# A change to a kernel

A Trainium2 kernel in raw Bass. Each change is traced through the code before it is run; then its result is given, and at the end why.

## The inputs

From the reference program:

~~~python
D_MODEL = 1024
BATCH = 1
SEQ = 256
DEPTH = 1
ML_HEADS = 4
ML_DQK = 128
ML_DV = 128
ML_W = ML_HEADS * ML_DQK
ML_CHUNK = 64
ML_CONV = 4
NSA_QH = 8
NSA_KVH = 2
NSA_DH = 64
NSA_GROUP = NSA_QH // NSA_KVH
NSA_W = NSA_QH * NSA_DH
NSA_KV_W = NSA_KVH * NSA_DH
CMP_BLOCK = 32
CMP_STRIDE = 16
CMP_HIDDEN = 256
SEL_BLOCK = 64
SEL_TOPN = 8
SEL_FORCE_BONUS = 1e4
WINDOW = 512
Q_BLOCK = 128
MEM_LEN = 256
MEM_HEADS = 4
MEM_DH = 128
MEM_W = MEM_HEADS * MEM_DH
N_EXPERTS = 32
TOP_K = 4
D_FF = D_MODEL
SWIGLU_ALPHA = 1.702
SWIGLU_LIMIT = 7.0
MOE_BLOCK = 256
N_BRANCH = 3
ROPE_THETA = 10000.0
EPS = 1e-6
NEG = -1e30
IN_SPLITS = (ML_W, ML_W, ML_HEADS * ML_DV, ML_HEADS * ML_DV, ML_HEADS, ML_HEADS,
             NSA_W, NSA_KV_W, NSA_KV_W, NSA_KV_W, NSA_KV_W, NSA_KV_W, NSA_KV_W, NSA_QH * 3,
             MEM_W, N_BRANCH * D_MODEL)
D_IN = sum(IN_SPLITS)
kernel_name = "hybrid_mlstm_nsa_memxattn_moe_block"
~~~

The reference program's inputs, by name, type and shape:

~~~text
x: float32 [1, 256, 1024]
mem: float32 [1, 256, 1024]
g_mix: float32 [1, 1024]
w_in: float32 [1, 1024, 6944]
ml_conv_w: float32 [1, 4, 1024]
ml_conv_b: float32 [1, 1024]
ml_b_i: float32 [1, 4]
ml_b_f: float32 [1, 4]
ml_g_out: float32 [1, 4, 128]
nsa_g_q: float32 [1, 64]
nsa_g_k: float32 [1, 3, 64]
cmp_pos_k: float32 [1, 32, 64]
cmp_w1_k: float32 [1, 32, 64, 256]
cmp_b1_k: float32 [1, 256]
cmp_w2_k: float32 [1, 256, 64]
cmp_pos_v: float32 [1, 32, 64]
cmp_w1_v: float32 [1, 32, 64, 256]
cmp_b1_v: float32 [1, 256]
cmp_w2_v: float32 [1, 256, 64]
g_mem: float32 [1, 1024]
w_mem_kv: float32 [1, 1024, 1024]
mem_g_q: float32 [1, 128]
mem_g_k: float32 [1, 128]
w_br_ml: float32 [1, 512, 1024]
w_br_nsa: float32 [1, 512, 1024]
w_br_mem: float32 [1, 512, 1024]
w_out: float32 [1, 1024, 1024]
g_ffn: float32 [1, 1024]
w_router: float32 [1, 1024, 32]
b_router: float32 [1, 32]
w_gu: float32 [1, 32, 1024, 2048]
b_gu: float32 [1, 32, 2048]
w_down: float32 [1, 32, 1024, 1024]
b_down: float32 [1, 32, 1024]
~~~

## The kernel

This version passes the check below. Parts that the changes do not touch are left out, as marked.

~~~python
from contextlib import ExitStack
import numpy as np
import concourse.bass as bass
from concourse import mybir
F32 = mybir.dt.float32
I32 = mybir.dt.int32
ALU = mybir.AluOpType
ACT = mybir.ActivationFunctionType
AX = mybir.AxisListType
P = 128
D = 1024
SEQ = 256
NT = SEQ // P
KT = D // P
NH_ML, DH_ML = 4, 128
QH, KVH, DH = 8, 2, 64
# ... lines 17 to 19 left out
NCMP = (SEQ - CMP_BLOCK) // CMP_STRIDE + 1
CONV = 4
NE, TOPK = 32, 4
SLOT_TOK = 32
ITEMS = NE + SEQ * TOPK // SLOT_TOK
PAIRS = ITEMS // 2
# ... lines 26 to 28 left out
AT_ORDER, AT_PACK, AT_LAST = NE, 2 * NE, 2 * NE + PAIRS
# ... lines 30 to 37 left out
SLOT = 4096
NSLOTS = 12
CHUNKS = [("mk", "mk1"), ("mv", "mv1"), ("mq", "mq1"), ("qk0", "qk1"), ("qk1", "qk3"), ("v", "v1"),
# ... lines 41 to 43 left out
          ("wo0", "wo01"), ("wo1", "wo11")]
SLOT_OF = {name: n % NSLOT for n, (name, _) in enumerate(CHUNKS)}
CHUNK_NO = {name: n for n, (name, _) in enumerate(CHUNKS)}
TRUNK_TURNS = [sum(slot == n for slot in SLOT_OF.values()) for n in range(NSLOT)]
FILLER = {0: [("pl00", -1), ("pl01", -1)], 1: [("pl10", -1)], 2: [("pl11", -1), ("bgn00", 0)], 3: [("bgn00", 1)],
# ... lines 49 to 55 stand in the diff
    jobs += ["mP0", "mP1", "ms2", "ms3", "nq0", "mo0", "mP2", "mP3", "nq1", "mo1", "ngate"]
    jobs += ["ST0", "MB0", "bgm00", "ST1", "MB1", "num0", "bgm01", "ST2", "MB2", "num1",
             "bgm10", "ST3", "MB3", "num2", "bgm11", "num3"]
    jobs += ["kcvc", "nkv0", "nkv1", "nqT0", "nqT1", "hmlT0", "hmlT1", "hk", "hv"]
    jobs += ["bgl00", "hkT", "hvT", "bgl01", "nkT0", "nkT1", "kc", "vc", "bgl10", "kcT", "bgl11"]
    jobs += ["sA0", "sB0", "sA1", "sB1"]
    jobs += [f"pm{x}" for x in four]
    for h in range(QH):
        jobs += [f"tA{h}", f"tB{h}"]
        if h % 2 == 0 and h + 2 < QH:
            jobs += [f"sA{h + 2}", f"sB{h + 2}", f"sA{h + 3}", f"sB{h + 3}"]
        jobs += [job for job, half in FILLER[h] if half < 1]
        if h % 2 == 1:
            jobs += [f"nv{h // 2}"]
    jobs += [f"pn{x}" for x in four]
    jobs += ["wo00", "wo01", "wo10"]
    return jobs
# ... lines 73 to 75 left out
TAIL = ["lT", "lg", "count", "rank", "first", "rT", "it", "itw"]
# ... lines 77 to 88 left out
def const_table():
# ... lines 90 to 117 left out
    half = DH // 2
    inv = np.power(10000.0, (-np.arange(half, dtype=np.float32) / np.float32(half)).astype(np.float64))
# ... lines 120 to 137 left out
CONST, CPART = const_table()
FIRST = CPART["mhalf"][0], CPART["slots"][0]
LATE = CPART["mask256"][0]
KEPT = CPART["ident"][0] - LATE
# ... lines 142 to 147 stand in the diff
            return ctx.enter_context(nc.sbuf_tensor(name, list(shape), dt))
        sems = {}
        def S(name):
            if name not in sems:
                sems[name] = ctx.enter_context(nc.semaphore(name))
            return sems[name]
        pieces = [("sp_", 3712), (None, 512), ("x_sb", 2048), ("ring", NSLOT * SLOT), ("qk", 2048), ("vo", 2056),
                  ("cp", 8 * (SEQ + 3)), ("nqr", 1024), ("nkv", NT * 512), ("bg1", 2048), ("bg0", 2048), ("mT", 2048),
                  ("uT", 2048), ("kcv", 158), ("vcol", 8 + VROWS), ("bcg", 288), ("st", 176),
                  ("gsb", NT * 24), ("bif", 2), ("wr", KT * NE)]
        spare = SLOT_LAST + SLOT - sum(n for _, n in pieces) - KEPT
        assert spare >= 0
        pieces += [(None, spare), ("cst", CONST.shape[1] - LATE), ("gcol", KT)]
# ... lines 161 to 166 left out
        kcv, vcol, bcg, st, cst, gcol = [where[x] for x in ("kcv", "vcol", "bcg", "st", "cst", "gcol")]
        qk = qk.rearrange("p (j t) -> p j t", j=8)
        ring = where["ring"].rearrange("p (s n) -> p s n", n=SLOT)
        slots_at = [LOOP_SP + SLOT * (n + 1) for n in range(10)] + [LOOP_SP, SLOT_LAST]
        slot = [mem[:, a:a + SLOT] for a in slots_at]
        uT = where["uT"].rearrange("p (k t) -> p k t", k=KT)
# ... lines 173 to 175 left out
        wr = where["wr"].rearrange("p (k n) -> p k n", k=KT)
# ... lines 177 to 183 left out
        idx = sb("idx", 1, AT_LAST + 1, dt=I32)
        banks = [ctx.enter_context(nc.psum_tensor(f"bank{i}", [P, 512], F32)) for i in range(NB)]
        bank_full = [S(f"bank_full{i}") for i in range(NB)]
        bank_free = [S(f"bank_free{i}") for i in range(NB)]
        w_full = [S(f"w_full{i}") for i in range(NSLOTS)]
# ... lines 189 to 197 left out
        def was_read(eng, job):
            eng.wait_ge(bank_free[BANK[job]], TURN[job] + 1)
        def mid(ap, n):
            return ap.unsqueeze(1).to_broadcast([ap.shape[0], n, ap.shape[1]])
        def last(ap, n):
            return ap.unsqueeze(2).to_broadcast([ap.shape[0], ap.shape[1], n])
# ... lines 204 to 207 left out
        memT = mT[:, :].rearrange("p (k t) -> p k t", k=KT)
        mergedT = mT[:, :].rearrange("p (k t) -> p k t", k=KT)
        mkv = sc[:, :].rearrange("p (i d) -> p i d", i=NT)
        pre = cp[:, :].rearrange("p (j t) -> p j t", j=8)
        x2 = sc[:, :].rearrange("p (i d) -> p i d", i=NT)
# ... lines 213 to 218 left out
        wgw = bg0[:, 128:384].rearrange("p (k n) -> p k n", k=KT)
# ... lines 220 to 255 left out
        Gm = sp_[:, 0:128].rearrange("p (i g n) -> p i g n", i=NT, g=2)
        STs = sp_[:, 128:384]
        xgT, xg_next = [sp_[:, 384 + 512 * n:896 + 512 * n].rearrange("p (c n) -> p c n", c=KT) for n in range(2)]
        gt, ut, sg = [sp_[:, 1408 + 256 * n:1664 + 256 * n] for n in range(3)]
        Gw = ut.rearrange("p (i g n) -> p i g n", i=NT, g=2)
        ar, actT = sg, gt
# ... lines 262 to 283 left out
        half, whole = route[0:32, 932:933], route[0:32, 934:935]
# ... lines 285 to 288 left out
        first, end = ends[:, 0:1], ends[:, 1:2]
        before = route[0:1, 752:752 + NE]
# ... lines 291 to 296 left out
        BG, BX, BH = banks[4], banks[5], [banks[6], banks[7]]
# ... lines 298 to 300 left out
        w_gu, b_gu, w_dn = A["w_gu"][0], A["b_gu"][0], A["w_down"][0]
        block = ctx.enter_context(nc.Block())
        def slot_no(q, odd):
            return q if not odd else NSLOT + q if q < 4 else 6 + q
        def load_chunk(sp, e, q, odd):
            if q < 4:
                n, src = 2, w_gu[e].rearrange("(p c) n -> p c n", p=P)[:, 2 * q:2 * q + 2, :]
            else:
                n, src = 4, w_dn[e].rearrange("(p r) n -> p r n", p=P)[:, 4 * (q - 4):4 * (q - 4) + 4, :]
            n_slot = slot_no(q, odd)
            sp.dma_start(slot[n_slot].rearrange("p (c n) -> p c n", c=n), src).then_inc(w_full[n_slot], 16)
        def strips(a):
            return a[0:P:32, :]
        def lines(a):
            return a.rearrange("a (n p) -> (a n) p", p=P)
        vec_rows = [(lines(A["g_mix"]), 0, 8), (A["ml_conv_w"][0].rearrange("j (n p) -> (j n) p", p=P), 8, 32),
                    (lines(A["ml_conv_b"]), 40, 8), (lines(A["cmp_b1_k"]), 48, 2), (lines(A["cmp_b1_v"]), 50, 2),
# ... lines 318 to 330 stand in the diff
                "mk": cols(w_mkv, 0), "mv": cols(w_mkv, 512), "mq": cols(w_in, C_MQ),
                "qk0": cols(w_in, 0), "qk1": cols(w_in, 512), "v": cols(w_in, C_V), "o": cols(w_in, C_O),
                "nq": cols(w_in, C_NQ), "nkv": cols(w_in, C_NKV), "kcvc": cols(w_in, C_KCVC, 256),
                "w1k": A["cmp_w1_k"][0].rearrange("(m l) d f -> (l d) m f", l=2),
# ... lines 335 to 339 left out
            for b, name in enumerate(("bgl", "bgn", "bgm")):
                for h in range(2):
                    src[f"{name}{h}"] = cols(w_in, C_BR + D * b + 512 * h)
            def everywhere(dst, a):
                sp.dma_start(dst, a.partition_broadcast(P)).then_inc(S("bc_in"), 16)
            for n, (name, _) in enumerate(CHUNKS):
                s = src[name]
                if n >= NSLOT:
# ... lines 348 to 357 stand in the diff
                    continue
                sp.dma_start(dst, s).then_inc(w_full[n % NSLOT], 16)
                if n == 1:
                    for args in vec_rows:
# ... lines 362 to 364 left out
                    sp.dma_start(gcol, A["g_ffn"][0].rearrange("(p c) -> p c", c=KT)).then_inc(S("gcol_in"), 16)
# ... lines 366 to 378 left out
            load_chunk(sp, 1, 0, True)
            for q in (5, 0, 1):
                arrived(sp, ("bgn01", "bgn11", None, None, None, "pl11")[q])
                load_chunk(sp, 0, q, False)
            arrived(sp, "nv3")
            load_chunk(sp, 1, 1, True)
            arrived(sp, "pn11")
            load_chunk(sp, 0, 2, False)
# ... lines 387 to 392 left out
            load_chunk(sp, 1, 2, True)
            for q in (3, 4):
                arrived(sp, f"wo{q - 3}1")
                load_chunk(sp, 0, q, False)
            arrived(sp, "lT")
            load_chunk(sp, 1, 3, True)
            arrived(sp, "rank")
            sp.wait_ge(S("x2_ready"), 2)
# ... lines 401 to 407 stand in the diff
                    sp.wait_ge(S("gu_done"), f * 4 + (q + 1))
                    load_chunk(sp, ahead, q, not odd)
                    if q == 2:
                        sp.wait_ge(S("brow_used"), f + 1)
                        sp.dma_start(strips(brow[not odd]),
# ... lines 413 to 423 stand in the diff
            sp.wait_ge(S("out_done"), 16 * 2 * NT)
        @block.gpsimd
        def _(pool):
            powers = [0]
# ... lines 428 to 448 left out
        def _(pe):
# ... lines 450 to 456 left out
            def done(mm, job):
                mm.then_inc(bank_full[BANK[job]], 1)
            def chunk(name):
                n = CHUNK_NO[name]
                pe.wait_ge(w_full[n % NSLOT], 16 * (n // NSLOT + 1))
                return ring[:, n % NSLOT, :]
            def transposes(job, parts):
# ... lines 464 to 466 left out
                done(mm, job)
            def tiles(a):
                return [a[:, k, :] for k in range(KT)]
            def natural(jobs, w, n, src=tiles(uT), kt=KT, c0=0):
                for i, job in jobs:
                    b = begin(job)
                    for k in range(kt):
                        mm = nc.tensor.matmul(b[:, 0:n], src[k][:, P * i:P * i + P], w[:, k, c0:c0 + n],
                                              start=k == 0, stop=k == kt - 1)
                    done(mm, job)
            def slot3(name, kt, n):
                return chunk(name)[:, 0:kt * n].rearrange("p (k n) -> p k n", k=kt)
            pe.wait_ge(S("warm_zero"), 1)
            for _ in range(4):
                nc.tensor.matmul(banks[NB - 1][:, 0:256], mq[:, 0:P], mq[:, 0:256], start=True, stop=True)
# ... lines 482 to 506 stand in the diff
            for i in range(NT):
                pe.wait_ge(S("x_norm"), i + 1)
                for h in range(2):
                    transposes(f"uT{i}{h}", [(P * k, un[:, i, P * (4 * h + k):P * (4 * h + k) + P]) for k in range(4)])
            pe.wait_ge(S("cst_in"), 32)
            natural([(i, f"mv{i}") for i in range(NT)], slot3("mv", KT, 512), 512, src=tiles(memT))
            for x in ("00", "01", "10", "11"):
                was_read(pe, f"uT{x}")
            natural([(i, f"mq{i}") for i in range(NT)], slot3("mq", KT, 512), 512)
            for n in range(4):
                w = slot3(f"qk{n // 2}", KT, 512)
                b = begin(f"qk{n}")
                for j in range(2):
                    c0 = 256 * (n % 2) + P * j
                    for k in range(KT):
                        mm = nc.tensor.matmul(b[:, 256 * j:256 * j + 256], w[:, k, c0:c0 + P], uT[:, k, :],
                                              start=k == 0, stop=k == KT - 1)
                done(mm, f"qk{n}")
# ... lines 525 to 527 left out
            natural([(i, f"v{i}") for i in range(NT)], slot3("v", KT, 512), 512)
            pe.wait_ge(S("small_in"), 16 * 4)
            b = begin("gw")
            for k in range(KT):
                g = k % 4
                mm = nc.tensor.matmul(b[32 * g:32 * g + 32, 0:SEQ], wgw[:, k, :], uT[:, k, :], start=k < 4, stop=k >= 4)
            done(mm, "gw")
# ... lines 535 to 541 left out
            done(mm, "gif")
# ... lines 543 to 545 left out
            def mem_scores(h):
# ... lines 547 to 550 left out
                done(mm, f"ms{h}")
            def mem_turn(h):
                pe.wait_ge(S("memP"), h + 1)
                transposes(f"mP{h}", [(256 * m + P * i, Pm[h % 2][:, i, P * m:P * m + P]) for m in range(2) for i in range(NT)])
            def mem_out(pair):
# ... lines 556 to 562 left out
                done(mm, f"mo{pair}")
            mem_scores(0)
            mem_scores(1)
            natural([(i, f"o{i}") for i in range(NT)], slot3("o", KT, 512), 512)
# ... lines 567 to 569 left out
            mem_turn(0)
            mem_turn(1)
            mem_scores(2)
            mem_scores(3)
            natural([(0, "nq0")], slot3("nq", KT, 512), 512)
            mem_out(0)
            mem_turn(2)
            mem_turn(3)
            natural([(1, "nq1")], slot3("nq", KT, 512), 512)
# ... lines 579 to 582 left out
            done(mm, "ngate")
            def ml_scores(h):
# ... lines 585 to 587 left out
                done(mm, f"ST{h}")
                b = begin(f"MB{h}")
                mm = nc.tensor.matmul(b[:, 0:256], ident[0:4, h:h + 1].to_broadcast([4, P]), r_M, start=True, stop=True)
                done(mm, f"MB{h}")
            def ml_out(h):
# ... lines 593 to 598 left out
                done(mm, f"num{h}")
            def turned(job, w, c0, src, kt):
                b = begin(job)
                for j in range(2):
                    for k in range(kt):
                        mm = nc.tensor.matmul(b[:, 256 * j:256 * j + 256], w[:, k, c0 + P * j:c0 + P * j + P], src[k],
                                              start=k == 0, stop=k == kt - 1)
                done(mm, job)
            def bgate(name, hh, j):
                turned(f"{name}{hh}{j}", slot3(f"{name}{hh}", KT, 512), 256 * j, tiles(uT), KT)
# ... lines 609 to 624 left out
            w = slot3("kcvc", KT, 256)
            b = begin("kcvc")
            for j in range(2):
                for k in range(KT):
                    mm = nc.tensor.matmul(b[:, 256 * j:256 * j + 256], w[:, k, P * j:P * j + P], uT[:, k, :],
                                          start=k == 0, stop=k == KT - 1)
            done(mm, "kcvc")
            natural([(i, f"nkv{i}") for i in range(NT)], slot3("nkv", KT, 512), 512)
# ... lines 633 to 638 left out
            for n, (name, job) in enumerate((("w1k", "hk"), ("w1v", "hv"))):
# ... lines 640 to 646 left out
                done(mm, job)
            bgate("bgl", 0, 0)
            for n, job in enumerate(("hk", "hv")):
# ... lines 650 to 653 left out
                done(mm, job + "T")
# ... lines 655 to 664 left out
            done(mm, "kc")
# ... lines 666 to 671 left out
            done(mm, "vc")
# ... lines 673 to 678 left out
            def nsa_scores(h0):
                j, g = h0 // 2, h0 // GROUP
                two = (0, 1)
                late, early = [], []
                for u in two:
                    late.append(begin(f"sA{h0 + u}"))
                    early.append(begin(f"sB{h0 + u}"))
                rows = [slice(DH * u, DH * u + DH) for u in two]
                for br in range(2):
                    for u in two:
                        mm = nc.tensor.matmul(late[u][:, 256 * br:256 * br + 256], qT[rows[u], j, P:SEQ],
                                              kT[rows[u], 2 * br + g, :], start=True, stop=True)
                        if br == 1:
                            done(mm, f"sA{h0 + u}")
                for br in range(2):
                    for u in two:
                        nc.tensor.matmul(early[u][:, P * br:P * br + P], qT[rows[u], j, 0:P],
                                         kT[rows[u], 2 * br + g, 0:P], start=True, stop=True)
                for i in range(NT):
                    o = 256 + NCMP * i
                    for u in two:
                        mm = nc.tensor.matmul(early[u][:, o:o + NCMP], qT[rows[u], j, P * i:P * i + P],
                                              kcT[rows[u], NCMP * g:NCMP * g + NCMP], start=True, stop=True)
                        if i == NT - 1:
                            done(mm, f"sB{h0 + u}")
# ... lines 704 to 711 left out
            def nsa_out(h):
# ... lines 713 to 719 left out
                o = [b[DH * (hh % 2):DH * (hh % 2) + DH, :] for hh in pair]
                t = [PTn[hh % 2] for hh in pair]
# ... lines 722 to 729 left out
                done(mm, f"nv{h // 2}")
            def project(name, wname, hT):
                w = slot3(wname, 4, D)
                for hh in range(2):
                    for j in range(2):
                        turned(f"{name}{hh}{j}", w, 512 * hh + 256 * j, hT, 4)
# ... lines 736 to 742 left out
            def filler(job, half):
                hh, j = int(job[3 - (half < 0)]), int(job[-1])
                if half < 0:
                    turned(job, slot3("wbl", 4, D), 512 * hh + 256 * j, hT_ml, 4)
                    return
                if half == 0:
                    gate_bank[job] = begin(job)
                w = slot3(f"bgn{hh}", KT, 512)
                b, c0 = gate_bank[job], 256 * j + P * half
                for k in range(KT):
                    mm = nc.tensor.matmul(b[:, 256 * half:256 * half + 256], w[:, k, c0:c0 + P], uT[:, k, :],
                                          start=k == 0, stop=k == KT - 1)
                if half == 1:
                    done(mm, job)
            for h in range(QH):
# ... lines 758 to 760 left out
                for job, half in FILLER[h]:
                    filler(job, half)
                nsa_out(h)
            w = slot3("wbn", 4, D)
            for hh in range(2):
                for j in range(2):
                    job = f"pn{hh}{j}"
                    b = begin(job)
                    for u in range(2):
                        c0 = 512 * hh + 256 * j + P * u
# ... lines 771 to 774 left out
                    done(mm, job)
            mg = tiles(mergedT)
            def wo(hh, i):
                w = slot3(f"wo{hh}", KT, 512)
                b = begin(f"wo{hh}{i}")
                for k in range(KT):
                    pe.wait_ge(S("merged"), 5 + k // 2)
                    mm = nc.tensor.matmul(b[:, :], mg[k][:, P * i:P * i + P], w[:, k, :], start=k == 0, stop=k == KT - 1)
                done(mm, f"wo{hh}{i}")
# ... lines 784 to 796 left out
            for k in range(KT):
# ... lines 798 to 801 left out
            done(mm, "lT")
# ... lines 803 to 806 left out
            done(mm, "lg")
            for name in ("pn00", "pn01", "pn10", "pn11", "wo00", "wo01", "wo10", "wo11"):
                was_read(pe, name)
            def keep_x1(i, hh):
                nc.tensor.matmul(ACC[i][hh][:, :], ident, x_sb[:, i, 512 * hh:512 * hh + 512],
                                 start=True, stop=False, skip_group_check=True)
            def add_b_down():
                for g in range(4):
                    nc.tensor.matmul(ACC[g // 2][g % 2][:, :], wTs[32 * g:32 * g + 32, 0:P], b_dn[32 * g:32 * g + 32, :],
                                     start=False, stop=False, skip_group_check=True)
            def warm(b, n, a=cst[:, KEPT:KEPT + 320]):
                for _ in range(n):
                    nc.tensor.matmul(b[:, 0:a.shape[1]], ident, a, start=True, stop=True, skip_group_check=True)
            for i in range(NT):
                for hh in range(2):
                    keep_x1(i, hh)
# ... lines 823 to 834 left out
            done(mm, "count")
# ... lines 836 to 838 left out
            done(nc.tensor.matmul(b[:, NE:2 * NE], C("strict"), sel[:, 1, :], start=False, stop=True), "rank")
# ... lines 840 to 842 left out
            b = begin("first")
            done(nc.tensor.matmul(b[0:NE, 0:2 * NE + 1], nit.to_broadcast([NE, NE]), AA, start=True, stop=True), "first")
# ... lines 845 to 850 left out
            done(nc.tensor.matmul(b[0:NE, 384:512], w_it[:, 1, 0:NE], ident, start=True, stop=True), "rT")
# ... lines 852 to 862 left out
            done(mm, "it")
# ... lines 864 to 866 left out
            for name in ("rank", "first"):
                was_read(pe, name)
            def item_weights():
                b = begin("itw")
                for i in range(NT):
                    mm = nc.tensor.matmul(b[:, ITEMS * i:ITEMS * i + ITEMS], wTs[0:NE, P * i:P * i + P], Eit,
                                          start=True, stop=True)
# ... lines 874 to 898 stand in the diff
                        mm = nc.tensor.matmul(ACC[t][hh][:, :], STs[0:64, P * t:P * t + P],
                                              y_sb[0:64, 512 * hh:512 * hh + 512], start=False, stop=False, skip_group_check=True)
                mm.then_inc(S("left_scattered"), 1)
            def right_scatter(pairs):
                pe.wait_ge(S("y_evac"), pairs * 2)
                pe.wait_ge(S("weights_low"), 1)
                pe.wait_ge(S("last_y"), 1)
                for t in range(NT):
                    for hh, r in ((0, slice(64, P)), (1, slice(0, 64))):
                        mm = nc.tensor.matmul(ACC[t][hh][:, :], STs[r, P * t:P * t + P],
                                              y_sb[r, 512 * hh:512 * hh + 512], start=False, stop=True, skip_group_check=True)
                        mm.then_inc(S("sum_ready"), 1)
            def bias(n, row):
                for s in range(4):
                    p = 32 * s
                    mm = nc.tensor.matmul(BH[n][p:p + 32, :], ones[p:p + 1, 0:32], brow[row][p:p + 1, :],
                                          start=False, stop=False, skip_group_check=True)
# ... lines 916 to 918 left out
            def landed(q, e, odd):
                n_slot = slot_no(q, odd)
                pe.wait_ge(w_full[n_slot], e * 8 + (8 if odd else 16 * (trunk_turns(n_slot) + 1)))
                return slot[n_slot]
            def up(q, e, n, odd):
                w = landed(q, e, odd).rearrange("p (c n) -> p c n", c=2)
                for c in range(2):
                    k = 2 * q + c
                    if k == 5:
                        pe.wait_ge(brow_in[odd], e * 8 + (8 if odd else 16))
                    for s in range(4):
                        mm = nc.tensor.matmul(BH[n][32 * s:32 * s + 32, :], xgT[:, k, 32 * n:32 * n + 32],
                                              w[:, c, 512 * s:512 * s + 512], start=k == 0, stop=k == KT - 1,
                                              skip_group_check=True)
                mm.then_inc(S("gu_done"), 1)
            def turn_weights(j):
                pe.wait_ge(S("Gw_ready"), j + 1)
                for t in range(NT):
                    mm = nc.tensor.transpose(BX[:, 256 + P * t:256 + P * t + P], Gw[:, t].rearrange("p g n -> p (g n)"), ident)
                mm.then_inc(S("st_full"), 1)
            def down(d, e, odd):
                w = landed(4 + d, e, odd).rearrange("p (r n) -> p r n", r=4)
                for r in range(4):
                    o, two = 32 * (4 * d + r), r % 2
                    for hh in range(2):
                        mm = nc.tensor.matmul(BG[64 * hh + 32 * two:64 * hh + 32 * two + 32, :], actT[:, o:o + 32],
# ... lines 945 to 950 stand in the diff
                with pe.Else():
                    work(0)
            def pair(j, first=False):
                pack = pe.value_load(idx[0:1, bass.ds(j + AT_PACK, 1)], min_val=0, max_val=NE ** 3 - 1)
                left, right, before = pack & 31, (pack >> 5) & 31, pack >> 10
                i = j * 2
                def two_up(e, n):
                    def work(odd):
                        up(0, e, n, odd)
                        up(1, e, n, odd)
                    either(e, work)
                def third_up(e, n):
                    def work(odd):
                        up(2, e, n, odd)
                        bias(n, odd)
                    either(e, work)
                if not first:
                    pe.wait_ge(S("x_live"), j * 2 + 1)
                    two_up(left, 0)
                    pe.wait_ge(S("act_turned"), i)
                    pe.wait_ge(S("y_evac"), i - 1)
                    either(before, lambda odd: down(0, before, odd))
                pe.wait_ge(S("x_live"), j * 2 + 2)
                third_up(left, 0)
# ... lines 975 to 993 stand in the diff
            gather_half(0, 0)
            item_weights()
            pe.wait_ge(S("x_live"), 1)
            up(0, 0, 0, 0)
            was_read(pe, "itw")
            gather_half(0, 1)
            up(1, 0, 0, 0)
            pe.wait_ge(S("idx_ready"), 1)
            last_pair = pe.value_load(idx[0:1, AT_LAST:], min_val=NE // 2 - 1, max_val=PAIRS - 1)
            was_read(pe, "it")
# ... lines 1004 to 1018 stand in the diff
        def _(act):
            def copy(job, dst, src):
                arrived(act, job)
                read(nc.scalar.activation(dst, src, ACT.Copy), job)
            act.dma_start(gvec, lines(A["g_mem"])).then_inc(S("gvec_in"), 16)
            for i in range(NT):
                act.wait_ge(mem_in[i], 16)
# ... lines 1026 to 1033 left out
            def copy_and_square(job, dst, sq):
                arrived(act, job)
                nc.scalar.activation(dst, bank(job)[:, :], ACT.Copy)
                read(nc.scalar.activation(sq, bank(job)[:, :], ACT.Square), job)
            for x in ("10", "11"):
                arrived(act, f"memT{x}")
            act.wait_ge(S("rstd_done"), NT)
            for i in range(NT):
                job, r = f"mk{i}", st[:, 8 + i:9 + i]
# ... lines 1043 to 1102 left out
            def gate(name, dst, hh, j):
                job = f"{name}{hh}{j}"
                arrived(act, job)
                o = 1024 * hh + 512 * j
                read(nc.scalar.activation(dst[:, o:o + 512], bank(job)[:, :], ACT.Sigmoid), job)
# ... lines 1108 to 1197 left out
            def keep_normed(i):
                act.wait_ge(S("rstd_done"), 17 + i)
                nc.scalar.activation(x2[:, i, :].rearrange("p (c d) -> p d c", c=KT), x_sb[:, i, :].rearrange("p (d c) -> p d c", c=KT),
# ... lines 1201 to 1209 left out
            keep_normed(1)
            arrived(act, "rT")
            nc.scalar.activation(rTs, bank("rT")[0:NE, 0:256], ACT.Copy).then_inc(S("ranks_turned"), 1)
            copy("rT", wTs, bank("rT")[:, 256:512])
# ... lines 1214 to 1220 stand in the diff
                    ins = nc.scalar.activation(y_sb[64 * n:64 * n + 64, 512:1024], BG[64:P, :], ACT.Copy)
                ins.then_inc(S("y_evac"), 1)
            def weights(j):
                act.wait_ge(S("st_full"), j + 1)
                nc.scalar.activation(STs, BX[:, 256:512], ACT.Copy).then_inc(S("st_evac"), 1)
            def pair(j, first=False):
# ... lines 1227 to 1234 stand in the diff
            pair(0, first=True)
            with act.Fori(1, last_pair + 1) as j:
                pair(j)
            act.wait_ge(S("left_scattered"), 1)
            nc.scalar.activation(STs[0:64, :], STs[64:P, :], ACT.Copy).then_inc(S("weights_low"), 1)
            results(last_pair * 2 + 1, 1, last=True)
            for i in range(NT):
                act.wait_ge(S("sum_ready"), 2 * i + 2)
                nc.scalar.activation(x2[:, i, 512:1024], ACC[i][1][:, :], ACT.Copy).then_inc(S("right_out"), 1)
                act.wait_ge(S("right_out"), i + 1)
                act.dma_start(out_t[:, i, 512:1024], x2[:, i, 512:1024]).then_inc(S("out_done"), 16)
        @block.vector
        def _(dve):
# ... lines 1248 to 1256 left out
            def rstd(dst, src, n):
                step(V.tensor_scalar(dst, src, 1.0 / n, EPS, ALU.mult, ALU.add), "mean_ready")
# ... lines 1259 to 1262 left out
            def turned_in(name, dst, g0):
                for i in range(NT):
                    for h in range(2):
                        job = f"{name}{i}{h}"
                        arrived(dve, job)
                        read(V.tensor_tensor(dst[:, 4 * h:4 * h + 4, P * i:P * i + P],
                                             bank(job)[:, :].rearrange("p (k t) -> p k t", k=4),
                                             last(vcol[:, g0 + 4 * h:g0 + 4 * h + 4], P), ALU.mult), job)
            arrived(dve, "vecT")
            step_read(V.tensor_copy(vcol[:, 0:8], bank("vecT")[:, 0:8]), "vecT")
            turned_in("memT", memT, 0)
# ... lines 1274 to 1289 left out
            def head_norm(x, ss, g, hd, sq, nh):
                step(V.tensor_reduce(ss, sq, AX.X, ALU.add))
                rstd(ss, ss, hd)
                step(V.tensor_tensor(x, x, last(ss, hd), ALU.mult))
                return V.tensor_tensor(x, x, mid(g, nh), ALU.mult)
            for name, x, sq, g, o in (("mk", mkv[:, :, 0:512], sqA, g_mk, 16), ("mq", mqn, sqB, g_mq, 24)):
# ... lines 1296 to 1332 left out
            def mem_norm(h):
# ... lines 1334 to 1336 left out
                step(V.tensor_tensor(Pm[h % 2], Pm[h % 2], last(c, 256), ALU.mult), "memP")
# ... lines 1338 to 1348 left out
            def rope(dst, src, cos, sin, nh):
                pr = src.shape[0]
# ... lines 1351 to 1353 left out
                lo, hi = src[:, :, 0:32], src[:, :, 32:64]
                V.tensor_tensor(a, lo, c, ALU.mult)
                step(V.tensor_tensor(b, hi, s, ALU.mult))
                for d in dst:
# ... lines 1358 to 1361 left out
                for d in dst:
# ... lines 1363 to 1395 left out
            for i in range(NT):
                ins = V.tensor_tensor(hml[:, i], num[:, :, i, 0:P], last(st[:, 160 + 4 * i:164 + 4 * i], P), ALU.mult)
# ... lines 1398 to 1402 left out
            step(V.tensor_tensor(hv, hv, last(st[:, 168:176], P), ALU.mult))
# ... lines 1404 to 1409 left out
            for n in range(2):
                for g in range(2):
                    src = k2[:, n, g, :]
                    src = bass.AP(src.tensor, src.offset, [list(src.ap[0]), [2, 16], [16, NCMP]])
                    pos = last(vcol[:, 60 + 16 * n:76 + 16 * n], NCMP)
                    step(V.tensor_tensor(blk[:, n, :, NCMP * g:NCMP * g + NCMP], src, pos, ALU.add), "blk_ready")
# ... lines 1416 to 1435 left out
            def merge(name, gates, first, parts=range(4)):
                for n in parts:
# ... lines 1438 to 1440 left out
                    if first:
# ... lines 1442 to 1464 left out
            def nsa_weights(h):
# ... lines 1466 to 1477 left out
                V.tensor_tensor(s1, s1, last(st[:, o + 4:o + 6], 256), ALU.mult)
                V.tensor_tensor(s0, s0, last(st[:, o + 1:o + 3], P), ALU.mult)
# ... lines 1480 to 1499 left out
            def x1_part(hh, i):
                job = f"wo{hh}{i}"
                arrived(dve, job)
                xs = x_sb[:, i, 512 * hh:512 * hh + 512]
                step_read(V.tensor_tensor(xs, xs, bank(job)[:, :], ALU.add), job)
            for hh, i in ((0, 0), (0, 1), (1, 0)):
                x1_part(hh, i)
            for h in range(2):
                if h == 1:
                    x1_part(1, 1)
                for i in range(NT):
                    job = f"xT{i}{h}"
                    arrived(dve, job)
                    read(V.tensor_tensor(uT[:, 4 * h:4 * h + 4, P * i:P * i + P],
                                         bank(job)[:, :].rearrange("p (k t) -> p k t", k=4),
                                         last(vcol[:, 92 + 4 * h:96 + 4 * h], P), ALU.mult), job)
# ... lines 1516 to 1544 left out
            step(V.tensor_tensor(wts, wts, last(st[:, 122:124], NE), ALU.mult), "wts_ready")
# ... lines 1546 to 1565 left out
            arrived(dve, "first")
            total = bank("first")[0:NE, 2 * NE:2 * NE + 1]
            V.tensor_scalar(half, total, 0.5, None, ALU.mult)
            step(V.tensor_scalar(whole, total, 0.5, WHOLE, ALU.mult, ALU.add))
            step(V.scalar_tensor_tensor(out=pad, in0=whole, scalar=-WHOLE, in1=half, op0=ALU.add, op1=ALU.not_equal))
            V.scalar_tensor_tensor(out=pairs, in0=pad, scalar=0.5, in1=half, op0=ALU.mult, op1=ALU.add)
            step_read(V.scalar_tensor_tensor(out=starts, in0=C("later")[0:NE, :], scalar=pad, in1=bank("first")[0:NE, 0:2 * NE],
                                             op0=ALU.min, op1=ALU.add), "first")
# ... lines 1574 to 1576 left out
            step(V.tensor_scalar(Eit, k, first, None, ALU.is_ge))
            V.tensor_scalar(Ait, k, first, -float(SLOT_TOK), ALU.subtract, ALU.mult)
# ... lines 1579 to 1582 left out
            V.tensor_copy(idx[0:1, AT_LAST:], nlast)
            step(V.tensor_copy(idx[0:1, 0:NE], before))
            arrived(dve, "it")
            step(V.tensor_copy(rank_it[:, :, 0:ITEMS], bank("it")[:, 0:2 * ITEMS].rearrange("p (i k) -> p i k", i=2)))
            def of_pair(table, j, n):
                return table[:, :, bass.ds(j * 2, 2)].unsqueeze(3).to_broadcast([P, NT, 2, n])
            def slots(n):
                return C("slots")[:, 0:n].unsqueeze(1).unsqueeze(1).to_broadcast([P, NT, 2, n])
            def onehot(j):
                V.tensor_tensor(Gm, slots(32), of_pair(rank_it, j, 32), ALU.is_equal).then_inc(S("G_ready"), 1)
# ... lines 1593 to 1598 left out
            step(V.tensor_tensor(packs, seat_row, mid(C("pack")[0:1, :], PAIRS), ALU.mult))
            step(V.tensor_reduce(packed, packs, AX.X, ALU.add))
            step(V.scalar_tensor_tensor(out=packed[:, 1:], in0=seat_row[:, 0:PAIRS - 1, 1], scalar=float(NE * NE), in1=packed[:, 1:],
                                        op0=ALU.mult, op1=ALU.add))
            step_read(V.tensor_copy(idx[0:1, AT_ORDER:AT_ORDER + NE], bank("it")[0:1, 3 * ITEMS:3 * ITEMS + NE]), "it")
# ... lines 1604 to 1611 stand in the diff
                h = BH[n][:, :].rearrange("p (f two) -> p f two", two=2)
                g, u = gt, ut
                V.tensor_scalar(g, h[:, :, 0], LIMIT, None, ALU.min).then_inc(S("g_clip"), 1)
                V.tensor_scalar(u, h[:, :, 1], -LIMIT, LIMIT, ALU.max, ALU.min).then_inc(S("u_clip"), 1)
                if live:
                    go_live(1)
# ... lines 1618 to 1621 left out
                V.scalar_tensor_tensor(out=ar.rearrange("p (r f) -> p f r", r=8), in0=u.rearrange("p (f r) -> p f r", r=8), scalar=1.0,
                                       in1=g.rearrange("p (f r) -> p f r", r=8), op0=ALU.add, op1=ALU.mult).then_inc(S("act_ready"), 1)
                dve.wait_ge(S("act_ready"), i + 1)
                V.transpose(actT, ar).then_inc(S("act_turned"), 1)
            def pair(j, first=False, final=False):
# ... lines 1627 to 1635 stand in the diff
                if not final:
                    dve.wait_ge(S("g_evac"), j * 2 + 2)
                    dve.wait_ge(S("gu_done"), j * 8 + 6)
                    go_live(0)
                activate(j * 2 + 1, 1, live=not final)
# ... lines 1641 to 1651 stand in the diff
                pair(j)
            pair(last_pair, final=True)
            dve.wait_ge(S("down_done"), last_pair * 4 + 4)
            V.tensor_copy(y_sb[0:64, 512:1024], BG[64:P, :]).then_inc(S("last_y"), 1)
            for i in range(NT):
                dve.wait_ge(S("sum_ready"), 2 * i + 1)
                V.tensor_copy(x2[:, i, 0:512], ACC[i][0][:, :]).then_inc(S("left_out"), 1)
# ... lines 1659 to 1662 left out
def kernel(**inputs):
# ... lines 1664 to 1667 left out
    for name in _INS:
        a = np.ascontiguousarray(inputs[name])
        arrays[f"in_{name}"] = a
        A[name] = nc.dram_tensor(f"in_{name}", a.shape, mybir.dt.from_np(a.dtype), kind="ExternalInput").ap()
# ... lines 1672 to 1676 left out
    return r.results[0]["out"]
~~~

## The check

Each version is built for the chip and then run in the instruction-level simulator with its race detector on. The run must end, and the outputs must be finite and agree with the reference within bounds. A version can fail by a data race, a semaphore race, a deadlock, NaN or inf, wrong values, a read of memory that it has not written, or a refusal by the build. The simulator fills memory that was never written with NaN and refuses most reads of bytes that still belong to an earlier tile.

## Change 1, to the kernel above

~~~diff
--- before.py
+++ after.py
@@ -49,7 +49,7 @@
           4: [("bgn01", 0), ("bgn01", 1)], 5: [("bgn10", 0)], 6: [("bgn10", 1), ("bgn11", 0)], 7: [("bgn11", 1)]}
 def job_order():
     four = [f"{a}{b}" for a in range(2) for b in range(2)]
-    jobs = ["vecT"] + [f"memT{x}" for x in four] + ["mk0", "mk1"]
+    jobs = ["vecT", "memT00", "memT01", "mk0", "mk1", "memT10", "memT11"]
     jobs += ["vec2T"] + [f"uT{x}" for x in four]
     jobs += ["mv0", "mv1", "mq0", "mq1", "qk0", "qk1", "qk2", "qk3"]
     jobs += ["mkT0", "mkT1", "v0", "v1", "gw", "mqT0", "mqT1", "gif", "ms0", "ms1", "o0", "o1", "gT"]
@@ -142,6 +142,7 @@
 VROWS = 92
 LOOP_SP = 2176
 SLOT_LAST = LOOP_SP + 11 * SLOT
+SLOT_ODD_LAST = 11
 def hybrid_layer(nc, A, const, out):
     with ExitStack() as ctx:
         def sb(name, *shape, dt=F32):
@@ -318,13 +319,15 @@
                     (A["cmp_pos_k"][0].rearrange("(m l) d -> m (l d)", l=2), 52, 16),
                     (A["cmp_pos_v"][0].rearrange("(m l) d -> m (l d)", l=2), 68, 16), (lines(A["g_ffn"]), 84, 8)]
         mem_in = (S("mem_in0"), S("mem_in1"))
+        mk_in = (S("mk_quarter0"), S("mk_quarter1"), S("mk_quarter2"), w_full[0])
         def load_rows(eng, a, r, n):
             eng.dma_start(vec[r:r + n, :], a).then_inc(S("vec_in"), 16)
         @block.sync
         def _(sp):
             sp.dma_start(cst[:, FIRST[0] - LATE:FIRST[1] - LATE], const[:, FIRST[0]:FIRST[1]]).then_inc(S("first_in"), 16)
-            for i in range(NT):
+            def mem_rows(i):
                 sp.dma_start(memn[:, i, :], A["mem"][0][P * i:P * i + P, :]).then_inc(mem_in[i], 16)
+            mem_rows(0)
             def cols(a, c0, n=512):
                 return a[:, c0:c0 + n].rearrange("(c p) n -> p c n", p=P)
             src = {
@@ -348,10 +351,16 @@
                     arrived(sp, CHUNKS[n - NSLOT][1])
                 dst = ring[:, n % NSLOT, 0:s.shape[1] * s.shape[2]].rearrange("p (c n) -> p c n", c=s.shape[1])
                 if n == 0:
-                    sp.dma_start(dst[:, 0:4, :], s[:, 0:4, :]).then_inc(S("mk_half"), 16)
+                    def quarter(n):
+                        sp.dma_start(dst[:, 2 * n:2 * n + 2, :], s[:, 2 * n:2 * n + 2, :]).then_inc(mk_in[n], 16)
+                    quarter(0)
+                    mem_rows(1)
+                    quarter(1)
                     sp.wait_ge(mem_in[0], 16)
-                    sp.dma_start(dst[:, 4:8, :], s[:, 4:8, :]).then_inc(w_full[0], 16)
-                    sp.wait_ge(S("mk_half"), 16)
+                    quarter(2)
+                    sp.wait_ge(mem_in[1], 16)
+                    quarter(3)
+                    sp.wait_ge(mk_in[1], 16)
                     for i in range(NT):
                         sp.dma_start(x_sb[:, i, :], A["x"][0][P * i:P * i + P, :]).then_inc(S(f"x_in{i}"), 16)
                     sp.wait_ge(w_full[0], 16)
@@ -401,7 +410,7 @@
             load_chunk(sp, 1, 4, True)
             sp.wait_ge(S("wts_ready"), 1)
             load_chunk(sp, 1, 5, True)
-            def load_round(n, odd):
+            def load_round(n, odd, final=False):
                 f = sp.value_load(idx[0:1, bass.ds(n, 1)], min_val=0, max_val=ITEMS - 1)
                 ahead = sp.value_load(idx[0:1, bass.ds(n + (AT_ORDER + 1), 1)], min_val=0, max_val=NE - 1)
                 for q in range(4):
@@ -413,11 +422,19 @@
                                      b_gu[bass.ds(ahead, 1), :].rearrange("o (s n) -> (o s) n", s=4)).then_inc(brow_in[not odd], 16)
                 for q in (4, 5):
                     sp.wait_ge(S("down_done"), f * 2 + (q - 3))
-                    load_chunk(sp, ahead, q, not odd)
+                    if q == 5 and final:
+                        for h, sem in ((0, w_full[SLOT_ODD_LAST]), (1, S("last_half"))):
+                            o = SLOT // 2 * h
+                            src = w_dn[ahead].rearrange("(p r) n -> p (r n)", p=P)[:, SLOT + o:SLOT + o + SLOT // 2]
+                            sp.dma_start(slot[SLOT_ODD_LAST][:, o:o + SLOT // 2], src).then_inc(sem, 16)
+                    else:
+                        load_chunk(sp, ahead, q, not odd)
             sp.wait_ge(S("idx_ready"), 1)
-            with sp.Fori(0, NE // 2 - 1) as r:
+            with sp.Fori(0, NE // 2 - 2) as r:
                 load_round(r * 2 + 1, True)
                 load_round(r * 2 + 2, False)
+            load_round(NE - 3, True)
+            load_round(NE - 2, False, final=True)
             for i in range(NT):
                 sp.wait_ge(S("left_out"), i + 1)
                 sp.dma_start(out_t[:, i, 0:512], x2[:, i, 0:512]).then_inc(S("out_done"), 16)
@@ -482,25 +499,26 @@
             pe.wait_ge(S("first_in"), 16)
             pe.wait_ge(S("gvec_in"), 16)
             transposes("vecT", [(0, gvec)])
-            for i in range(NT):
+            def mem_turn(i):
                 pe.wait_ge(mem_in[i], 16)
                 for h in range(2):
                     transposes(f"memT{i}{h}", [(P * k, memn[:, i, P * (4 * h + k):P * (4 * h + k) + P]) for k in range(4)])
+            mem_turn(0)
             w = ring[:, 0, :].rearrange("p (k n) -> p k n", k=KT)
             both = [begin("mk0"), begin("mk1")]
-            for half in range(2):
+            def mk_part(n, i):
+                was_read(pe, f"memT{i}{n // 2}")
+                pe.wait_ge(mk_in[n], 16)
+                for k in range(2 * n, 2 * n + 2):
+                    mm = nc.tensor.matmul(both[i][:, :], memT[:, k, P * i:P * i + P], w[:, k, :], start=k == 0, stop=k == KT - 1)
+                if n == 3:
+                    done(mm, f"mk{i}")
+            mk_part(0, 0)
+            mem_turn(1)
+            mk_part(0, 1)
+            for n in range(1, 4):
                 for i in range(NT):
-                    was_read(pe, f"memT{i}{half}")
-                if half == 0:
-                    pe.wait_ge(S("mk_half"), 16)
-                else:
-                    pe.wait_ge(w_full[0], 16)
-                for k in range(4 * half, 4 * half + 4):
-                    for i in range(NT):
-                        mm = nc.tensor.matmul(both[i][:, :], memT[:, k, P * i:P * i + P], w[:, k, :],
-                                              start=k == 0, stop=k == KT - 1)
-                        if k == KT - 1:
-                            done(mm, f"mk{i}")
+                    mk_part(n, i)
             pe.wait_ge(S("vec_in"), 16 * len(vec_rows))
             b = begin("vec2T")
             done(nc.tensor.transpose(b[:, 0:VROWS], vec, ident[0:VROWS, 0:VROWS]), "vec2T")
@@ -874,25 +892,33 @@
                 done(mm, "itw")
                 assert at[0] == len(JOBS)
             def gather_half(j, half):
-                b = (BX, BG)[half]
                 for c in range(4):
                     for t in range(NT):
-                        o = P * (4 * half + c)
-                        mm = nc.tensor.matmul(b[:, 64 * c:64 * c + 64], x2[:, t, o:o + P],
+                        o, a = P * (4 * half + c), 256 * half + 64 * c
+                        mm = nc.tensor.matmul(BX[:, a:a + 64], x2[:, t, o:o + P],
                                               Gm[:, t].rearrange("p g n -> p (g n)"), start=t == 0, stop=t == NT - 1)
                 mm.then_inc(S("g_full"), 1)
-            def gather(j, y_before=None):
+            def gather(j):
                 pe.wait_ge(S("G_ready"), j + 1)
-                gather_half(j, 0)
-                if y_before is not None:
-                    pe.wait_ge(S("y_evac"), y_before)
-                gather_half(j, 1)
+                for half in range(2):
+                    gather_half(j, half)
             def scatter():
                 for t in range(NT):
                     for hh in range(2):
                         mm = nc.tensor.matmul(ACC[t][hh][:, :], STs[:, P * t:P * t + P],
                                               y_sb[:, 512 * hh:512 * hh + 512], start=False, stop=False, skip_group_check=True)
                 mm.then_inc(S("scattered"), 1)
+            def last_down():
+                down(0, NE - 1, 1)
+                w = landed(5, NE - 1, 1).rearrange("p (r n) -> p r n", r=4)
+                for r in range(4):
+                    if r == 2:
+                        pe.wait_ge(S("last_half"), 16)
+                    o, two = 32 * (4 + r), r % 2
+                    for hh in range(2):
+                        mm = nc.tensor.matmul(BG[64 * hh + 32 * two:64 * hh + 32 * two + 32, :], actT[:, o:o + 32],
+                                              w[:, r, 512 * hh:512 * hh + 512], start=False, stop=r >= 2, skip_group_check=True)
+                mm.then_inc(S("down_done"), 1)
             def left_scatter():
                 for t in range(NT):
                     for hh in range(2):
@@ -945,6 +971,9 @@
                                               w[:, r, 512 * hh:512 * hh + 512],
                                               start=d == 0 and r < 2, stop=d == 1 and r >= 2, skip_group_check=True)
                 mm.then_inc(S("down_done"), 1)
+            def both_down(e, odd):
+                for d in range(2):
+                    down(d, e, odd)
             def either(seat_no, work):
                 with pe.If((seat_no & 1) > 0):
                     work(1)
@@ -975,19 +1004,19 @@
                 if not first:
                     either(before, lambda odd: down(1, before, odd))
                 either(left, lambda odd: up(3, left, 0, odd))
-                if first:
-                    gather(1)
-                else:
-                    gather(j + 1, i)
+                if not first:
                     pe.wait_ge(S("st_evac"), j)
+                gather(j + 1)
+                pe.wait_ge(S("act_turned"), i + 1)
+                if not first:
+                    pe.wait_ge(S("y_evac"), i)
+                either(left, lambda odd: both_down(left, odd))
+                if not first:
                     scatter()
                 two_up(right, 1)
+                pe.wait_ge(S("g_evac"), i + 2)
                 turn_weights(j)
-                pe.wait_ge(S("act_turned"), i + 1)
-                pe.wait_ge(S("g_evac"), i + 2)
-                either(left, lambda odd: down(0, left, odd))
                 third_up(right, 1)
-                either(left, lambda odd: down(1, left, odd))
                 either(right, lambda odd: up(3, right, 1, odd))
             pe.wait_ge(S("x2_ready"), 2)
             pe.wait_ge(S("G_ready"), 1)
@@ -1004,15 +1033,11 @@
             pair(0, first=True)
             with pe.Fori(1, last_pair + 1) as j:
                 pair(j)
-            last_seat = (pe.value_load(idx[0:1, bass.ds(last_pair + AT_PACK, 1)], min_val=0, max_val=NE ** 3 - 1) >> 5) & 31
             pe.wait_ge(S("y_evac"), last_pair * 2 + 1)
             pe.wait_ge(S("st_evac"), last_pair + 1)
             left_scatter()
             pe.wait_ge(S("act_turned"), last_pair * 2 + 2)
-            def last_down(odd):
-                down(0, last_seat, odd)
-                down(1, last_seat, odd)
-            either(last_seat, last_down)
+            last_down()
             warm(BH[0], 1, x2[:, 0, 0:128])
             right_scatter(last_pair + 1)
         @block.scalar
@@ -1214,7 +1239,9 @@
             def gates(i):
                 act.wait_ge(S("g_clip"), i + 1)
                 nc.scalar.activation(sg, gt, ACT.Sigmoid, scale=ALPHA).then_inc(S("g_sig"), 1)
-            def results(i, n, last=False):
+            def results(i, n, scattered=None, last=False):
+                if scattered is not None:
+                    act.wait_ge(S("scattered"), scattered)
                 act.wait_ge(S("down_done"), i * 2 + 2)
                 ins = nc.scalar.activation(y_sb[64 * n:64 * n + 64, 0:512], BG[0:64, :], ACT.Copy)
                 if not last:
@@ -1227,8 +1254,8 @@
                 if not first:
                     results(j * 2 - 1, 1)
                 gates(j * 2)
+                results(j * 2, 0, None if first else j)
                 weights(j)
-                results(j * 2, 0)
                 gates(j * 2 + 1)
             act.wait_ge(S("idx_ready"), 1)
             last_pair = act.value_load(idx[0:1, AT_LAST:], min_val=NE // 2 - 1, max_val=PAIRS - 1)
@@ -1604,8 +1631,8 @@
             step(V.tensor_copy(idx[0:1, AT_PACK:AT_PACK + PAIRS], packed), "idx_ready")
             def go_live(half):
                 V.tensor_copy(xgT[:, 4 * half:4 * half + 4, :], xg_next[:, 4 * half:4 * half + 4, :]).then_inc(S("x_live"), 1)
-            def gathered(dst, half, b, sem):
-                V.tensor_tensor(dst[:, 4 * half:4 * half + 4, :], b[:, 0:256].rearrange("p (c n) -> p c n", c=4),
+            def gathered(dst, half, sem):
+                V.tensor_tensor(dst[:, 4 * half:4 * half + 4, :], BX[:, 256 * half:256 * half + 256].rearrange("p (c n) -> p c n", c=4),
                                 last(gcol[:, 4 * half:4 * half + 4], 64), ALU.mult).then_inc(sem, 1)
             def activate(i, n, live=False):
                 dve.wait_ge(S("gu_done"), i * 4 + 4)
@@ -1627,9 +1654,9 @@
                 activate(j * 2, 0)
                 if not first:
                     dve.wait_ge(S("st_full"), j)
-                for half, b in ((0, BX), (1, BG)):
+                for half in range(2):
                     dve.wait_ge(S("g_full"), j * 2 + (half + 3))
-                    gathered(xg_next, half, b, S("g_evac"))
+                    gathered(xg_next, half, S("g_evac"))
                 if not final:
                     onehot(j + 2)
                 weighted(j)
@@ -1641,11 +1668,11 @@
             dve.wait_ge(S("gcol_in"), 16)
             last_pair = dve.value_load(idx[0:1, AT_LAST:], min_val=NE // 2 - 1, max_val=PAIRS - 1)
             dve.wait_ge(S("g_full"), 1)
-            gathered(xgT, 0, BX, S("x_live"))
+            gathered(xgT, 0, S("x_live"))
             arrived(dve, "itw")
             step_read(V.tensor_copy(w_it[:, :, :], bank("itw")[:, 0:2 * ITEMS].rearrange("p (i k) -> p i k", i=2)), "itw")
             dve.wait_ge(S("g_full"), 2)
-            gathered(xgT, 1, BG, S("x_live"))
+            gathered(xgT, 1, S("x_live"))
             onehot(1)
             pair(0, first=True)
             with dve.Fori(1, last_pair) as j:
~~~

### Trace

**1. Diff inventory.**
- `jobs`: `mk0`, `mk1` move ahead of `memT10`, `memT11`.
- `SLOT_ODD_LAST = 11`; `mk_in` holds three new semaphores plus `w_full[0]`.
- Sync: mem rows and mk quarters are interleaved.
- `load_round`: `final` splits chunk 5 into two DMAs, on `w_full[11]` and `last_half`. The loop loses one trip, and two rounds are peeled.
- PE trunk: `mk_part` works by quarter.
- `gather_half`: both halves go to BX, columns 0:256 and 256:512.
- `last_down` uses fixed seat 31; `both_down` is new; `pair` is reordered.
- ACT: `results` waits on `scattered` and now precedes `weights`.
- DVE: `gathered` reads BX for both halves.

**2. Trunk order.** Does PE begin jobs in list order? It runs `vecT`, `mem_turn(0)` (memT00, memT01), `begin("mk0")`, `begin("mk1")`, then `mem_turn(1)`. That matches the new list. The seven jobs precede `vec2T`, and `banks[7]` exists. NB itself is in an unseen line. The later `def mem_turn(h)` rebinds the name only after these calls.

**3. Quarter data.** `mk_part(n, i)` reads k = 2n and 2n+1, waits `memT{i}{n // 2}`, and waits 16 on `mk_in[n]`. Quarter 3 adds 16 to `w_full[0]`, once as before, so later totals stand. `mk1` is done last (n=3, i=1), and the slot's reload waits on it. DVE reads memT00 first, needing nothing from mk, so the interleaved `mem_turn(1)` makes no cycle. The sync waits on `mem_in` depend only on DMAs already issued.

**4. Final rounds.** The old loop gave n = 1..30. The new one gives r = 0..13, so n = 1..28, then 29 and 30. For n=30, `ahead` reads `idx[63]`, which is order entry 31. The target is odd slot `slot_no(5, True)` = 11. The source is columns 4096..8191 of an 8192-wide row view, or rows 4..7, matching `load_chunk` for q=5. Both halves fit 2048 columns.

**5. Counts for seat 31.** `landed(5, 31, 1)` waits 31*8+8 = 256. Slot 11 receives sixteen increments of 16 for seats 1, 3, ..., 31, so 256 covers only the first half of seat 31. `last_down` waits `last_half` at r=2, closing the other half there. Could `pair` run `down(1, 31, 1)` without that wait? Only if seat 31 owns several items. With 1024 assignments over 32 experts, the least loaded expert has at most 32 tokens, hence one item. The seat direction is set in unseen lines, so no fault is charged here.

**6. Last seat.** The old code read it as the right member of the last pair. A fixed 31 agrees if seats are laid in order and each has an item; `min_val=NE // 2 - 1` implies at least 32 items. The odd flag 1 fits. Flags: `down(0)` starts, and the copied second half uses `start=False` and stops at r ≥ 2. It adds one `down_done`, the same total.

**7. Pair order, y_sb and BG.** Pair 1 (i=2): PE waits `st_evac` 1, gathers pair 2, waits `act_turned` 3 and `y_evac` 2, then writes BG. `y_evac` 2 means results(1) has read BG. `scatter` then uses `y_sb`. Can ACT overwrite `y_sb[0:64]` first, as downs now precede the scatter? `act.wait_ge(S("scattered"), scattered)` with j=1 closes that. STs is overwritten only after `st_full` 2, which follows scatter in PE order. Pair 0 skips the scatter waits consistently.

**8. Deadlock.** In pair 1, ACT does results(1), gates(2), results(2), weights(1). results(2) needs `scattered` 1 and the downs. These need `act_turned` 3 from DVE after gates(2), and `y_evac` 2, already given. turn_weights(1) needs `g_evac` 4, which DVE supplies after `st_full` 1. No cycle appears. A middle j repeats this. In the epilogue, `y_evac` 2*last+1 comes from results(2*last).

**9. BX columns 256:512.** Can gather half 1 overwrite turned weights before ACT copies them? `pe.wait_ge(S("st_evac"), j)` precedes the gather. Can `turn_weights(j)` overwrite half 1 before DVE reads it? `pe.wait_ge(S("g_evac"), i + 2)` stands between. The byte ranges are ordered.

**10. BX as a bank.** What is DVE doing while half 1 is written? PE runs `for half in range(2): gather_half(j, half)` with no wait between halves, and each half ends in `then_inc(S("g_full"), 1)`. In pair 0, gather(1) half 0 brings `g_full` to 3. DVE then passes `dve.wait_ge(S("g_full"), j * 2 + (half + 3))` = 3 and reads BX[:, 0:256] on all 128 partitions. PE is free at that moment to run eight matmuls into BX[:, 256:512], on the same four quadrants. Formerly half 1 went to BG, a different bank.

**11. Does anything else order them?** Before that read DVE runs `activate(j * 2, 0)`, which waits `gu_done` from up(3, left), issued before the gather, and ACT's sigmoid. The `st_full` wait is for pair j-1. None follows half 1. PE's `g_evac` wait comes after half 1. The prologue differs: `pe.wait_ge(S("x_live"), 1)` separates its halves. The Trainium skill's PSUM page says a TensorE write and a VectorE read in one bank and quadrant at the same time collide even on disjoint columns, and that protection must be by bank and quadrant, not address.

**12. Is the overlap reachable?** activate is a few 256-element operations on DVE and ACT, beginning as the gather begins. Half 0 is eight matmuls with fresh weights, and half 1 another eight. DVE may arrive during half 1, once per pair. If activate always outlasts both halves, the accesses do not meet in time, but no semaphore guarantees that.

**13. Weighing.** The byte hazards, counts and flags close on the printed lines, with seat ordering unseen. The one open access is DVE's half-0 read of BX against PE's half-1 write to the same bank, first possible in pair 0. The likely outcome is a PSUM bank conflict. The doubt is whether the overlap occurs, or is judged by bank rather than by bytes.

Verdict before the run: it fails with a data race (chance of passing: 47 in 100).

### Result

The version failed with a data race.

~~~text
PsumBankConflict: PSUM bank conflict (core 0): DVE READ(bank5) and the earlier PE WRITE(bank5) both use PSUM bank 5, partitions 0-31, and nothing orders them: the earlier instruction is PE instruction #992 and engine DVE is only synchronized with PE instructions through #984.
Prior Instruction I-2018 :  PE Matmult out=[dt.float32@bank5_set+448:[[512, 128], [1, 64]]] in=[dt.float32@mem_set+64:[[51656, 128], [1, 64]], dt.float32@sc_set+1920:[[2048, 128], [1, 128]]] start_tensor_calc=False stop_tensor_calc=True tile_size=(128, 128) tile_position=(0, 0)  update:S[g_full]++1
Current Instruction I-4026 : DVE TensorTensor wait:S[g_full]>=3 out=[dt.float32@mem_set+896:[[51656, 128], [1, 256]]] in=[dt.float32@bank5_set:[[512, 128], [1, 256]], dt.float32@mem_set+51648:[[51656, 128], [1, 4], [0, 64]]] op=AluOpType.mult  update:S[g_evac]++1
~~~

## Trying a fix

Steps 10 and 11 found it. In pair 0, DVE's read waits `g_full` >= 3, which vouches for PE through #984; #992, eight matmuls later, ends half 1 at `bank5_set+448`. Waiting for both halves orders the whole bank and needs no new semaphore. The prologue already separates its halves.

~~~diff
--- before.py
+++ after.py
@@ -1655,6 +1655,6 @@
                 if not first:
                     dve.wait_ge(S("st_full"), j)
+                dve.wait_ge(S("g_full"), j * 2 + 4)
                 for half in range(2):
-                    dve.wait_ge(S("g_full"), j * 2 + (half + 3))
                     gathered(xg_next, half, S("g_evac"))
                 if not final:
~~~

PE adds two to `g_full` per gather after the prologue's two, so `j * 2 + 4` is its total after `gather(j + 1)`. Half 1 waits for nothing from DVE, so no cycle arises, and PE's later write of BX waits for `g_evac` of both reads. ACT's reads lie behind `st_evac` and `st_full`. What remains is a second fault in the reordered pair, the split last chunk or seat 31 that the first stop hid. Chance of passing: 85 in 100.

The patched version passed the check.

The pass confirms that `j * 2 + 4` orders DVE's reads after both halves and brings no deadlock or wrong count on the simulated run; the patched version was not run on a chip. The patch cures the fault. It gives up DVE's half-0 read beside PE's half-1 matmuls, an overlap that is not allowed once both halves share `BX`. The rest of the change stands, and the pass shows no other fault on the inputs checked.

## Why change 1 failed

The rule is that two engines' accesses to one PSUM bank and quadrant need an order between them, whatever columns they touch. By the Trainium skill's PSUM page, a TensorE write and a VectorE read there collide at disjoint columns too, so a chip would be harmed whenever the two overlap; not run there. Before the change half 1 went to `BG`, so DVE could read half 0 from `BX` meanwhile.

The trace in hindsight. The forecast was right. Step 10 decided it, with steps 9 and 11 separating byte order from bank order.

Steps 12 and 13 left open whether timing must overlap and whether bytes or banks count. The message settles both for the checker: lack of order on one bank suffices.

Steps 5 and 6 rested on left-out lines for seat order and on `min_val`. The patched version keeps the fixed seat 31 and `last_half` and passed, which supports both steps for the inputs checked. It also keeps the new order of `pair`, which bears out steps 7 and 8 there.

To carry over. When two PSUM regions that lived in separate banks are moved into one, check every engine's accesses, reads and writes alike, against the other engines' accesses by bank and quadrant. See that the semaphore count releasing a reader is reached only after every write to that bank and quadrant that does not itself wait for the read.
